# Rescheduling the last eight modulation blocks: half before the query products, half spread among them, with one later read of all eight

A Trainium2 kernel in raw Bass, reviewed for correctness before it was run.

## The reference

~~~python
import jax, jax.numpy as jnp
from jax import lax
import numpy as np
D_MODEL = 1024
BATCH = 1
SEQ = 128
DEPTH = 1
DEC_BATCH = 1
DEC_SEQ = 512
PAST_LEN = 128
GRID_W = 64
D_RNN = 1024
RNN_HEADS = 16
RNN_HB = D_RNN // RNN_HEADS
CONV_W = 4
RG_C = 8.0
D_POOL = 512
POOL_WINDOWS = (2, 4, 8, 16)
POOL_GROUPS = 4
POOL_GW = D_POOL // POOL_GROUPS
D_IN = 2 * D_RNN + D_POOL + 2 * D_MODEL
PEER_HEADS = 8
PEER_DKEY = 256
PEER_DHALF = PEER_DKEY // 2
N_KEYS = 128
N_EXPERTS = N_KEYS * N_KEYS
PEER_TOPK = 16
PEER_BLOCK = 128
EPS = 1e-6
POS_BASE = 10000.0
kernel_name = 'hybrid_rglru_pool_peer_flow_step'
def rmsnorm(x, g):
    xf = x.astype(jnp.float32)
    y = xf * lax.rsqrt(jnp.mean(xf * xf, axis=-1, keepdims=True) + EPS)
    return (y * g.astype(jnp.float32)).astype(x.dtype)
def grid_pos_embed(n_tokens, dtype):
    rows = n_tokens // GRID_W
    nq = D_MODEL // 4
    omega = 1.0 / (POS_BASE ** (jnp.arange(nq, dtype=jnp.float32) / nq))
    r = jnp.broadcast_to(jnp.arange(rows, dtype=jnp.float32)[:, None], (rows, GRID_W)).reshape(-1)
    col = jnp.broadcast_to(jnp.arange(GRID_W, dtype=jnp.float32)[None, :], (rows, GRID_W)).reshape(-1)
    er = r[:, None] * omega[None, :]
    ec = col[:, None] * omega[None, :]
    return jnp.concatenate([jnp.sin(er), jnp.cos(er), jnp.sin(ec), jnp.cos(ec)], axis=-1).astype(dtype)
def dwconv_centred(x, w, b):
    L = x.shape[1]
    xp = jnp.pad(x, ((0, 0), (CONV_W // 2, CONV_W - 1 - CONV_W // 2), (0, 0)))
    out = b
    for k in range(CONV_W):
        out = out + xp[:, k:k + L] * w[k]
    return out
def blockdiag(x, w, b):
    xh = x.reshape(x.shape[0], x.shape[1], RNN_HEADS, RNN_HB)
    return jnp.einsum('blhi,hij->blhj', xh, w).reshape(x.shape) + b
def linear_scan(a, b, h0):
    b = b.at[:, 0].add(a[:, 0] * h0)
    def combine(e1, e2):
        a1, b1 = e1
        a2, b2 = e2
        return a1 * a2, a2 * b1 + b2
    _, h = lax.associative_scan(combine, (a, b), axis=1)
    return h
def rglru_dir(x, wa, ba, wx, bx, lam, h0, reverse):
    xf = x.astype(jnp.float32)
    r = jax.nn.sigmoid(blockdiag(xf, wa.astype(jnp.float32), ba.astype(jnp.float32)))
    i = jax.nn.sigmoid(blockdiag(xf, wx.astype(jnp.float32), bx.astype(jnp.float32)))
    log_a = RG_C * r * jax.nn.log_sigmoid(lam.astype(jnp.float32))
    a = jnp.exp(log_a)
    bterm = jnp.sqrt(-jnp.expm1(2.0 * log_a)) * (i * xf)
    h0f = h0.astype(jnp.float32)
    if reverse:
        h = jnp.flip(linear_scan(jnp.flip(a, 1), jnp.flip(bterm, 1), h0f), 1)
        h_last = h[:, 0]
    else:
        h = linear_scan(a, bterm, h0f)
        h_last = h[:, -1]
    return h.astype(x.dtype), h_last.astype(x.dtype)
def pool_mix(x, pool_w, pool_b, pool_scale):
    B, L, _ = x.shape
    xf = x.astype(jnp.float32)
    cs = jnp.concatenate([jnp.zeros((B, 1, D_POOL), jnp.float32), jnp.cumsum(xf, axis=1)], axis=1)
    t = jnp.arange(L)
    outs = []
    for gi, w in enumerate(POOL_WINDOWS):
        lo = jnp.clip(t - w // 2, 0, L)
        hi = jnp.clip(t + w // 2, 0, L)
        csg = cs[..., gi * POOL_GW:(gi + 1) * POOL_GW]
        cnt = (hi - lo).astype(jnp.float32)[None, :, None]
        outs.append((csg[:, hi] - csg[:, lo]) / cnt)
    pooled = (jnp.concatenate(outs, axis=-1) - xf).astype(x.dtype)
    pg = pooled.reshape(B, L, POOL_GROUPS, POOL_GW)
    y = jnp.einsum('blgi,gij->blgj', pg, pool_w).reshape(B, L, D_POOL) + pool_b
    return y * pool_scale
def mixer(h, w_in, conv_w, conv_b, rg_wa, rg_ba, rg_wx, rg_bx, rg_lambda,
          w_up_rnn, pool_w, pool_b, pool_scale, w_up_pool, w_o, h0f, h0b):
    proj = h @ w_in
    s1, s2, s3, s4 = D_RNN, 2 * D_RNN, 2 * D_RNN + D_POOL, 2 * D_RNN + D_POOL + D_MODEL
    xr, yr, xp, ga, gb = proj[..., :s1], proj[..., s1:s2], proj[..., s2:s3], proj[..., s3:s4], proj[..., s4:]
    xr = dwconv_centred(xr, conv_w, conv_b)
    hf, sf = rglru_dir(xr, rg_wa[0], rg_ba[0], rg_wx[0], rg_bx[0], rg_lambda[0], h0f, False)
    hb, sb = rglru_dir(xr, rg_wa[1], rg_ba[1], rg_wx[1], rg_bx[1], rg_lambda[1], h0b, True)
    branch_a = ((hf + hb) * jax.nn.gelu(yr)) @ w_up_rnn
    branch_b = pool_mix(xp, pool_w, pool_b, pool_scale) @ w_up_pool
    merged = jax.nn.sigmoid(ga) * branch_a + jax.nn.sigmoid(gb) * branch_b
    return merged @ w_o, jnp.stack([sf, sb], axis=1)
def peer(h, wq, keys, u_tab, v_tab):
    B, L, D = h.shape
    T = B * L
    xt = h.reshape(T, D)
    q = (xt @ wq).reshape(T, PEER_HEADS, 2, PEER_DHALF)
    s = jnp.einsum('thpd,hpnd->thpn', q, keys).astype(jnp.float32)
    v1, i1 = lax.top_k(s[:, :, 0], PEER_TOPK)
    v2, i2 = lax.top_k(s[:, :, 1], PEER_TOPK)
    cand = (v1[..., :, None] + v2[..., None, :]).reshape(T, PEER_HEADS, PEER_TOPK * PEER_TOPK)
    sc, ci = lax.top_k(cand, PEER_TOPK)
    e = (jnp.take_along_axis(i1, ci // PEER_TOPK, axis=-1) * N_KEYS
         + jnp.take_along_axis(i2, ci % PEER_TOPK, axis=-1))
    g = jax.nn.softmax(sc, axis=-1).astype(h.dtype)
    nb = T // PEER_BLOCK
    hk = PEER_HEADS * PEER_TOPK
    def block(args):
        xb, eb, gbk = args
        ub = jnp.take(u_tab, eb, axis=0)
        act = jax.nn.gelu(jnp.einsum('cd,ced->ce', xb, ub))
        vb = jnp.take(v_tab, eb, axis=0)
        return jnp.einsum('ce,ced->cd', gbk * act, vb)
    out = lax.map(block, (xt.reshape(nb, PEER_BLOCK, D), e.reshape(nb, PEER_BLOCK, hk),
                          g.reshape(nb, PEER_BLOCK, hk)))
    return out.reshape(B, L, D)
def trunk_layer(x, mod, h0f, h0b, norm1_g, norm2_g, w_in, conv_w, conv_b, rg_wa, rg_ba, rg_wx, rg_bx,
                rg_lambda, w_up_rnn, pool_w, pool_b, pool_scale, w_up_pool, w_o,
                peer_wq, peer_keys, peer_u, peer_v):
    sh1, sc1, g1, sh2, sc2, g2 = jnp.split(mod.astype(x.dtype), 6, axis=-1)
    h = rmsnorm(x, norm1_g) * (1 + sc1) + sh1
    m, st = mixer(h, w_in, conv_w, conv_b, rg_wa, rg_ba, rg_wx, rg_bx, rg_lambda,
                  w_up_rnn, pool_w, pool_b, pool_scale, w_up_pool, w_o, h0f, h0b)
    x = x + g1 * m
    h = rmsnorm(x, norm2_g) * (1 + sc2) + sh2
    x = x + g2 * peer(h, peer_wq, peer_keys, peer_u, peer_v)
    return x, st
def setup_inputs(seed: int = 0) -> dict:
    key = jax.random.key(seed)
    ks = jax.random.split(key, 32)
    f32 = jnp.float32
    def nrm(k, shape, scale):
        return jax.random.normal(k, shape, f32) * scale
    a8 = jax.random.uniform(ks[14], (DEPTH, 2, D_RNN), f32, 0.9, 0.999)
    sig = a8 ** (1.0 / RG_C)
    rg_lambda = jnp.log(sig) - jnp.log1p(-sig)
    return {
        'x_prompt': nrm(ks[0], (BATCH, SEQ, D_MODEL), 1.0),
        'x_sample': nrm(ks[1], (DEC_BATCH, DEC_SEQ, D_MODEL), 1.0),
        'state_rglru': nrm(ks[2], (DEC_BATCH, DEPTH, 2, D_RNN), 0.5),
        'c': nrm(ks[3], (DEC_BATCH, D_MODEL), 1.0),
        'c_ctx': nrm(ks[4], (D_MODEL,), 1.0),
        'norm1_g': 1.0 + nrm(ks[5], (DEPTH, D_MODEL), 0.02),
        'norm2_g': 1.0 + nrm(ks[6], (DEPTH, D_MODEL), 0.02),
        'w_mod': nrm(ks[7], (DEPTH, D_MODEL, 6 * D_MODEL), D_MODEL ** -0.5),
        'b_mod': nrm(ks[8], (DEPTH, 6 * D_MODEL), 0.01),
        'w_in': nrm(ks[9], (DEPTH, D_MODEL, D_IN), D_MODEL ** -0.5),
        'conv_w': nrm(ks[10], (DEPTH, CONV_W, D_RNN), CONV_W ** -0.5),
        'conv_b': nrm(ks[11], (DEPTH, D_RNN), 0.01),
        'rg_wa': nrm(ks[12], (DEPTH, 2, RNN_HEADS, RNN_HB, RNN_HB), RNN_HB ** -0.5),
        'rg_ba': nrm(ks[13], (DEPTH, 2, D_RNN), 0.01),
        'rg_wx': nrm(ks[15], (DEPTH, 2, RNN_HEADS, RNN_HB, RNN_HB), RNN_HB ** -0.5),
        'rg_bx': nrm(ks[16], (DEPTH, 2, D_RNN), 0.01),
        'rg_lambda': rg_lambda,
        'w_up_rnn': nrm(ks[17], (DEPTH, D_RNN, D_MODEL), D_RNN ** -0.5),
        'pool_w': nrm(ks[18], (DEPTH, POOL_GROUPS, POOL_GW, POOL_GW), POOL_GW ** -0.5),
        'pool_b': nrm(ks[19], (DEPTH, D_POOL), 0.01),
        'pool_scale': 1.0 + nrm(ks[20], (DEPTH, D_POOL), 0.02),
        'w_up_pool': nrm(ks[21], (DEPTH, D_POOL, D_MODEL), D_POOL ** -0.5),
        'w_o': nrm(ks[22], (DEPTH, D_MODEL, D_MODEL), D_MODEL ** -0.5),
        'peer_wq': nrm(ks[23], (DEPTH, D_MODEL, PEER_HEADS * PEER_DKEY), D_MODEL ** -0.5),
        'peer_keys': nrm(ks[24], (DEPTH, PEER_HEADS, 2, N_KEYS, PEER_DHALF), PEER_DHALF ** -0.5),
        'peer_u': nrm(ks[25], (DEPTH, N_EXPERTS, D_MODEL), D_MODEL ** -0.5),
        'peer_v': nrm(ks[26], (DEPTH, N_EXPERTS, D_MODEL), 1.0),
        'final_g': 1.0 + nrm(ks[27], (D_MODEL,), 0.02),
    }
def reference(x_prompt, x_sample, state_rglru, c, c_ctx, norm1_g, norm2_g, w_mod, b_mod, w_in,
              conv_w, conv_b, rg_wa, rg_ba, rg_wx, rg_bx, rg_lambda, w_up_rnn, pool_w, pool_b,
              pool_scale, w_up_pool, w_o, peer_wq, peer_keys, peer_u, peer_v, final_g):
    xc = x_prompt
    xs = x_sample + grid_pos_embed(x_sample.shape[1], x_sample.dtype)[None]
    new_states = []
    for l in range(DEPTH):
        mod_ctx = (jax.nn.silu(c_ctx) @ w_mod[l] + b_mod[l])[None, None, :]
        mod_lat = (jax.nn.silu(c) @ w_mod[l] + b_mod[l])[:, None, :]
        h0 = jnp.zeros((xc.shape[0], D_RNN), xc.dtype)
        xc, st = trunk_layer(xc, mod_ctx, h0, h0, norm1_g[l], norm2_g[l], w_in[l], conv_w[l], conv_b[l],
                             rg_wa[l], rg_ba[l], rg_wx[l], rg_bx[l], rg_lambda[l], w_up_rnn[l], pool_w[l],
                             pool_b[l], pool_scale[l], w_up_pool[l], w_o[l], peer_wq[l], peer_keys[l],
                             peer_u[l], peer_v[l])
        new_states.append(st)
        xs, _ = trunk_layer(xs, mod_lat, state_rglru[:, l, 0], state_rglru[:, l, 1], norm1_g[l], norm2_g[l],
                            w_in[l], conv_w[l], conv_b[l], rg_wa[l], rg_ba[l], rg_wx[l], rg_bx[l],
                            rg_lambda[l], w_up_rnn[l], pool_w[l], pool_b[l], pool_scale[l], w_up_pool[l],
                            w_o[l], peer_wq[l], peer_keys[l], peer_u[l], peer_v[l])
    y_prompt = rmsnorm(xc, final_g)
    y_sample = rmsnorm(xs, final_g)
    new_state_rglru = jnp.stack(new_states, axis=1)
    return (y_prompt, y_sample, new_state_rglru)
_drawn_inputs = setup_inputs
def setup_inputs(seed=0):
    import zlib
    import numpy as np
    out = dict(_drawn_inputs(seed))
    spreads = {}
    factors = {'rg_ba': 32.162,
     'rg_bx': 16.334,
     'pool_b': 4.361,
     'pool_scale': 3.482,
     'final_g': 29.426,
     'conv_b': 2.73}
    for name, (base, spread) in spreads.items():
        noise = np.random.default_rng([zlib.crc32(name.encode()), seed]).standard_normal(out[name].shape)
        drawn = base * np.exp(spread * noise) if base else spread * noise
        out[name] = __import__('jax').numpy.asarray(drawn.astype(out[name].dtype))
    for name, factor in factors.items():
        out[name] = (out[name] * factor).astype(out[name].dtype)
    return out
~~~

## The kernel before

This version passed the check below.

Parts that the change does not touch are left out, as marked.

~~~python
import concourse.bass as bass
from concourse import mybir
D = 1024
KC = D // 128
TA, TB = 128, 512
T = TA + TB
HALF = T // 2
NT = T // 128
HEADS, TOPK, NKEY = 8, 16, 128
SLOTS = HEADS * TOPK
EPS = 1e-6
RAW, SPL, SBANKS = 4, 2, 2
GAP = 3
W = TA + GAP + TB + 1
WH = W // 2
PADX = 16
PW = PADX + TA + PADX + TB + PADX
BIG = -3.0e38
UR = 4
KS = 32
TD = TB - KS
C0 = TA + KS
U1, U2 = 68, 60
NG = SLOTS + KS * SLOTS // 128
D1 = 80
KEPT = 48
PAIRS = 112
V_N1, V_N2, V_BMOD, V_CW, V_CB, V_BA, V_BX, V_LAM, V_PB, V_PS, V_FG, V_ST, V_END = (
    0, 8, 16, 64, 96, 104, 120, 136, 152, 156, 160, 168, 184)
NB = 112
NE = 128
B_U, B_V = NB, NB + NE
def products():
    out = [("xp", 0), ("yr", 0), ("xp", 1), ("yr", 1), ("xp", 2), ("gb", 0), ("xp", 3), ("gb", 1), ("xr", 0), ("xr", 1)]
    for m in range(KC):
        out += beside(m)
    out += [("ga", m) for m in range(2, 6)]
    for m in range(KC):
        out.append(("upr", m))
        if m + 6 < KC:
            out.append(("ga", m + 6))
    return out + [("wo", m) for m in range(KC)] + [("wq", m) for m in range(16)]
def beside(m):
    if m == 0:
        return [("xr", 2), ("ga", 0), ("ga", 1), ("upp", 0)]
    if m < 6:
        return [("xr", m + 2), ("yr", m + 1), ("gb", m + 1), ("upp", m)]
    return [("yr", 7), ("gb", 7)] if m == 6 else [("upp", 6), ("upp", 7)]
def after(name, m):
    if name == "ga":
        return [14 + m] if m >= 2 else []
    if name == "upr":
        return [22 + m]
    if name == "wo":
        return [30 + 2 * m, 31 + 2 * m] if m < 2 else [32 + m]
    return []
def stream():
    out = [("mod", m) for m in range(RAW)]
    for name, m in products():
        out.append((name, m))
        out += [("mod", n) for n in after(name, m)]
        if (name, m) == ("wq", 1):
            out += [("mod", 40 + n) for n in range(8)]
    return out
G = {p: n for n, p in enumerate(products())}
POS = {p: n for n, p in enumerate(stream())}
def dram_block(name, m):
    if name == "mod":
        return m if m < 16 else 36 + 8 * ((m - 16) // 4) + 2 * ((m - 16) % 4) + 1
    base, step = {"xp": (16, 1), "xr": (20, 1), "yr": (28, 1), "ga": (36, 8), "upr": (38, 8), "gb": (40, 8),
                  "upp": (42, 8), "wo": (100, 1), "wq": (108, 1)}[name]
    return base + step * m
P_U = len(G)
P_V = P_U + NE
N_PAIR = P_U // 2
MODC = 416
def MODB(m):
    return 0 if 30 <= m < 40 else 1
S_H1, S_PB, S_A, S_MG, S_H2, S_END = 0, 8, 12, 20, 28, 36
def hold(eng, sem, value, settled):
    eng.wait_ge(sem, value)
    eng.sem_inc(settled, 1)
class Chain:
    def __init__(self, eng, sem, settled):
        self.eng, self.sem, self.settled, self.total, self.base, self.n, self.looping = eng, sem, settled, 0, 0, 0, False
    def enter(self, i, per):
        if not self.looping:
            self.total, self.looping = self.total + self.n, True
        self.base, self.n, self.per = i * per + self.total, 0, per
    def leave(self, times):
        assert self.n == self.per, (self.n, self.per)
        self.total += times * self.per
        self.base, self.n, self.looping = self.total, 0, False
    def link(self, ins):
        ins.then_inc(self.sem, 1)
        self.n += 1
    def wait(self):
        if isinstance(self.base, int):
            self.eng.wait_ge(self.sem, self.base + self.n)
        else:
            hold(self.eng, self.sem, self.base + self.n, self.settled)
    def step(self, ins):
        self.link(ins)
        self.wait()
def build(nc, xT, posT, cT, vecs_d, iota_d, invc_d, gw_d, pw_d, keys_d, wblk, ublk, u_tab, v_tab, ident_d, iota128_d, gel_d, gate_d, yT, st_out):
    f32, f32r, u32, bf16 = mybir.dt.float32, mybir.dt.float32r, mybir.dt.uint32, mybir.dt.bfloat16
    ALU, ACT, AX = mybir.AluOpType, mybir.ActivationFunctionType, mybir.AxisListType
    ds = bass.ds
    keep = []
    def sb(name, shape, dt=f32):
        g = nc.sbuf_tensor(name, shape, dt)
        t = g.__enter__()
        keep.append(g)
        return t
# ... lines 115 to 117 left out
    def sem(name):
        return nc.semaphore(name).__enter__()
# ... lines 120 to 132 left out
    csig = sb("csig", [128, KC * 2])
    mod = sb("mod", [128, 48, 2])
    scl1 = sb("scl1", [128, KC, 2])
    scl2 = sb("scl2", [128, KC, 2])
# ... lines 137 to 182 left out
    aLo = sb("aLo", [128, KC, T], f32r)
    sga = [sq[:, m % 2, :] if m < 2 or m >= 6 else sgaA[:, m - 2, :] for m in range(KC)]
    free_to(keys_mark)
    keysT = sb("keysT", [128, 16, NKEY])
# ... lines 187 to 196 left out
    CI = sb("CI", [128, 2, SLOTS], u32)
# ... lines 198 to 202 left out
    SC = sb("SC", [128, NT * SLOTS])
# ... lines 204 to 208 left out
    E = sb("E", [128, NG], u32)
# ... lines 210 to 219 left out
    P = [nc.psum_tensor(f"P{b}", [128, 2, 512], f32).__enter__() for b in range(4)]
    names = ("x_ld c_ld pos_ld small_ld keys_ld x_sv x_re tb_ready x_ready ones_ready csig_ready c_ready sq_done sq_used ms_ready std_ready norm_t "
# ... lines 222 to 225 left out
             "w_hi act_held eg_ready gel_free bank_free gmm_done oh_ready sm_ready tr2_done wf_ready "
             "whi_ready wlo_ready same_ready sum_done hi_first crow_mm crow_ready crow_tr mod_read").split()
    gel_st = [sem(f"gel_st{j}") for j in range(2)]
    gate_st = [sem(f"gate_st{j}") for j in range(2)]
# ... lines 230 to 243 left out
    NSMALL = 5
# ... lines 245 to 265 left out
    def _(sp_):
# ... lines 267 to 269 left out
        for n, (name, m) in enumerate(stream()):
            if n == RAW:
                for b in range(12):
                    if b == 4:
                        sp_.dma_start(x[:, :, :], xT).then_inc(s["x_ld"], 16)
                        sp_.dma_start(tb[:, :, 0:TB], posT).then_inc(s["pos_ld"], 16)
                    sp_.dma_start(modraw[:, b, :], wblk[dram_block("mod", RAW + b), :, :]).then_inc(mod_ld[b // 2], 16)
            if n == 6:
                for dst, src in ((invc[:, :, :], invc_d), (poolw[:, :, :], pw_d), (gw[:, :, :], gw_d),
# ... lines 279 to 288 left out
            if RAW <= n < 2 * RAW:
                sp_.wait_ge(s["crow_mm"], (n - RAW) // 2 + 1)
            elif n >= RAW:
                sp_.wait_ge(raw_used[j], n // RAW - 1)
            kk = 512 if name == "upp" else D
            sp_.dma_start(raw[:, j, 0:kk], wblk[dram_block(name, m), :, 0:kk]).then_inc(raw_ld[j], 16)
        with sp_.Fori(0, NE // RAW) as i:
# ... lines 296 to 336 left out
    def _(pool):
# ... lines 338 to 341 left out
        def low_of(name, m):
            g, r, kk = G[name, m], POS[name, m] % RAW, 512 if name == "upp" else D
            if g < 2:
                pool.wait_ge(s["hi_first"], g + 1)
            else:
                pool.wait_ge(s["w_hi"], g + 1)
            pool.tensor_tensor(wLo[:, g % 2, 0:kk], raw[:, r, 0:kk], wHi[:, g % 2, 0:kk].bitcast(f32),
# ... lines 349 to 396 left out
    def _(pe):
# ... lines 398 to 421 left out
        def modulation(m):
            n = POS["mod", m]
            pe.wait_ge(raw_ld[n % RAW], n // RAW * 16 + 16)
            for k in range(KC):
# ... lines 426 to 436 left out
        def modulation_rows(r):
            if r < 2:
                src = raw[:, 2 * r:2 * r + 2, :]
                for j in range(2 * r, 2 * r + 2):
                    pe.wait_ge(raw_ld[j], 16)
            else:
                src = modraw[:, 2 * r - 4:2 * r - 2, :]
                pe.wait_ge(mod_ld[r - 2], 32)
# ... lines 445 to 465 left out
        product("xp", 1, hHi, hLo)
        pool_matmul(0)
        product("yr", 1, hHi, hLo)
        product("xp", 2, hHi, hLo)
        pool_matmul(1)
        product("gb", 0, hHi, hLo)
        product("xp", 3, hHi, hLo)
        pool_matmul(2)
        product("gb", 1, hHi, hLo)
        product("xr", 0, hHi, hLo)
        pool_matmul(3)
        product("xr", 1, hHi, hLo)
        def gates(m, d):
            if d == 0:
                pe.wait_ge(s["conv_done"], m + 1)
            if m or d:
                pe.wait_ge(s["sig_done"], 2 * m + d)
            for kind in range(2):
                for h in range(2):
                    last = nc.tensor.matmul(P[2 + kind][:, h, 0:WH], gw[:, (d * 2 + kind) * 8 + m, :],
                                            xc[:, m % 2, h * WH:(h + 1) * WH], start=True, stop=True)
            last.then_inc(s["gates_done"], 1)
        for m in range(KC):
            gates(m, 0)
            for n, (name, b) in enumerate(beside(m)):
                if n == 1:
                    gates(m, 1)
                if name == "upp":
                    product(name, b, pbHi, pbLo, 4)
                else:
                    product(name, b, hHi, hLo)
        def modulations(name, m):
            for n in after(name, m):
                modulation(n)
        for m in range(2, 6):
            product("ga", m, hHi, hLo)
            if m == 2:
                pe.wait_ge(s["sig_done"], 2 * KC)
            modulations("ga", m)
        pe.wait_ge(s["lo_ready"], S_MG)
        for m in range(KC):
            product("upr", m, aHi, aLo)
            modulations("upr", m)
            if m + 6 < KC:
                product("ga", m + 6, hHi, hLo)
                modulations("ga", m + 6)
        for m in range(KC):
            product("wo", m, hHi, hLo, settled=S_MG if m == 0 else None)
            modulations("wo", m)
        norm_sum(1)
        pe.wait_ge(s["mod_read"], 1)
        for m in range(40, 48):
            modulation(m)
        pe.wait_ge(s["keys_ld"], 16)
        def scores(i, j):
            evicted(pe, "wq", i * 4 + j)
            if i * 4 + j < 2:
                pe.wait_ge(s["htok_ready"], j + 1)
            pr = 2 + j % 2
            if i * 4 + j >= 2:
                pe.wait_ge(s["S_ready"], i * 4 + j - 1)
            for t in range(NT):
                last = nc.tensor.matmul(P[pr][:, t // 4, (t % 4) * 128:(t % 4 + 1) * 128],
                                        qf[j % 2][:, t * 128:(t + 1) * 128],
                                        keysT[:, ds(i * 4 + j, 1), :].rearrange("p a n -> p (a n)"),
                                        start=True, stop=True)
            last.then_inc(s["score_done"], 1)
        def token_rows(n):
            if n:
                pe.wait_ge(s["mod_read"], 2)
            for k in range(KC):
                c0, c1 = ((0, TA), (TA, C0))[n]
                last = nc.tensor.transpose(P[2 + n][0:c1 - c0, k // 4, (k % 4) * 128:(k % 4 + 1) * 128],
                                           hs[:, k, c0:c1], ident[:, :])
            last.then_inc(s["tr_done"], 1)
        product("wq", 0, hHi, hLo, settled=S_H2)
        token_rows(0)
        for i in range(4):
            for j in range(4):
                if i * 4 + j < 15:
                    product("wq", i * 4 + j + 1, hHi, hLo)
                if i * 4 + j == 0:
                    token_rows(1)
                scores(i, j)
        pe.wait_ge(psum_free[0], N_PAIR)
        def expert_scores(i, n0, j):
            pe.wait_ge(raw_used[j], i + (B_U + n0) // 4)
            pe.wait_ge(s["gel_free"], i * 4 + (n0 + j + 1))
            for k in range(KC):
                for a, (w_, xs) in enumerate(((wHi, (hHi, hLo)), (wLo, (hHi,)))):
                    for b, x_ in enumerate(xs):
                        last = nc.tensor.matmul(P[0][:, j % 2, 0:TD], w_[:, j % 2, k * 128:(k + 1) * 128],
                                                x_[:, k, C0:T], start=(k == 0 and a == 0 and b == 0),
                                                stop=(k == KC - 1 and a == 1))
            last.then_inc(s["prod_done"], 1)
        with pe.Fori(0, U1 // 4) as i:
            for j in range(4):
                expert_scores(i, 0, j)
        pe.wait_ge(s["sm_ready"], 1)
        for t in range(4):
            for dst, src in ((P[1][:, 0, :], keysel[:, 0, :]), (P[1][:, 1, :], keysel[:, 1, :]), (P[3][:, 0, :], SC)):
                last = nc.tensor.transpose(dst[:, t * 128:(t + 1) * 128], src[:, (t + 1) * 128:(t + 2) * 128],
                                           ident[:, :])
        last.then_inc(s["tr2_done"], 1)
        with pe.Fori(0, U2 // 4) as i:
            for j in range(4):
                expert_scores(i, U1, j)
                for q in range(2):
                    pe.wait_ge(s["oh_ready"], i * 8 + (j * 2 + q + 1))
                    pe.wait_ge(s["bank_free"], i * 8 + (j * 2 + q + 1))
                    for n in range(4):
                        last = nc.tensor.matmul(P[1][:, q, n * 128:(n + 1) * 128], ohB[:, q, n, :], ohA[:, q, n, :],
                                                start=True, stop=True)
                    last.then_inc(s["gmm_done"], 1)
        def values(i, j, first=False, final=False):
            pe.wait_ge(raw_used[j], i + B_V // 4)
            pe.wait_ge(s["wlo_ready"], i * 4 + (j + 1))
            for k in range(KC):
                for a, (w_, xs) in enumerate(((wHi, (wfHi, wfLo)), (wLo, (wfHi,)))):
                    for b, x_ in enumerate(xs):
                        last = nc.tensor.matmul(P[k // 2][:, k % 2, 0:TD], w_[:, j % 2, k * 128:(k + 1) * 128],
# ... lines 587 to 608 left out
    def _(act):
# ... lines 610 to 620 left out
        def split(g):
            name, m = products()[g]
            n, kk = POS[name, m], 512 if name == "upp" else D
            act.wait_ge(raw_ld[n % RAW], n // RAW * 16 + 16)
            if g >= 2:
# ... lines 626 to 635 left out
        def normed(n, scl, sh0):
# ... lines 637 to 641 left out
            with act.Fori(0, KC) as k:
                act.wait_ge(s["norm_t"], k + (n * KC + 1))
                hk = hs[:, ds(k, 1), :].rearrange("p a n -> p (a n)")
                for g, (c0, c1) in enumerate(((0, TA), (TA, T))):
                    last = actf(hk[:, c0:c1], hk[:, c0:c1], ACT.Identity,
                                scale=scl[:, ds(k, 1), g:g + 1].rearrange("p a n -> p (a n)"),
                                bias=mod[:, ds(k + sh0, 1), g:g + 1].rearrange("p a n -> p (a n)"))
                last.then_inc(s["hF_ready"], 1)
                act.wait_ge(s["hF_ready"], k + (n * KC + 1))
                actf(hHi[:, ds(k, 1), :], hs[:, ds(k, 1), :], ACT.Copy).then_inc(s["hi_ready"], 1)
        act.sem_inc(s["w_hi"], 2)
        act.sem_inc(s["gel_free"], 2)
        act.sem_inc(s["bank_free"], 2)
        act.wait_ge(s["c_ld"], 48)
        actf(csig[:, :], cvec[:, :], ACT.Sigmoid).then_inc(s["csig_ready"], 1)
# ... lines 657 to 674 left out
        def pooled_out(m):
            if m == 0:
                act.wait_ge(s["x_sv"], 16)
            else:
                act.wait_ge(s["lo_ready"], S_PB + m)
            act.wait_ge(s["poolmm_done"], m + 1)
# ... lines 681 to 778 left out
        def q_out(j):
            if j < 14:
                split(G["wq", j] + 2)
            else:
                w_hi(G["wq", j] + 2, j % 2, B_U // RAW, j % 2)
            multiplied(act, "wq", j)
            if j >= 2:
                act.wait_ge(s["score_done"], j - 1)
            actf(qf[j % 2][:, :].rearrange("p (h n) -> p h n", h=2), P[j % 2][:, :, 0:HALF], ACT.Copy
                 ).then_inc(psum_free[j % 2], 1)
        def s_out(j):
            act.wait_ge(s["score_done"], j + 1)
            pr = 2 + j % 2
            S_ = score_of(j)
            actf(S_[:, 0:512], P[pr][:, 0, :], ACT.Copy)
            actf(S_[:, 512:640], P[pr][:, 1, 0:128], ACT.Copy).then_inc(s["S_ready"], 1)
        def token_rows(n):
            act.wait_ge(s["tr_done"], n + 1)
            if n == 0:
                last = actf(htok[:, :].rearrange("p (h n) -> p h n", h=2), P[2][:, :, :], ACT.Copy)
            else:
                for g in range(128 // KS):
                    last = actf(htok2[g * KS:(g + 1) * KS, :].rearrange("p (h n) -> p h n", h=2), P[3][0:KS, :, :], ACT.Copy)
# ... lines 802 to 836 left out
        def gates_out(t, half):
            if not isinstance(t, int):
                act.wait_ge(gate_st[half], t * 16)
                act.sem_inc(s["act_held"], 1)
            with act.Fori(0, 2) as i:
                for j in range(4):
# ... lines 843 to 873 left out
    def _(dve):
        V = nc.vector
        ch = Chain(dve, s["dve_c"], s["dve_held"])
        def los(n0, n, dst, hi, src):
            with dve.Fori(0, n) as k:
                dve.wait_ge(s["hi_ready"], k + (n0 + 1))
                V.tensor_tensor(dst[:, ds(k, 1), :], src[:, ds(k, 1), :], hi[:, ds(k, 1), :].bitcast(f32),
                                ALU.subtract).then_inc(s["lo_ready"], 1)
        def mods(m0, cnt):
            if m0:
                used(dve, "mod", m0 + cnt - 1)
            else:
                dve.wait_ge(s["crow_tr"], 1)
            for g in range(2):
                ch.link(V.tensor_tensor(mod[:, m0:m0 + cnt, g], P[3][:, MODB(m0), MODC + 2 * m0 + g:MODC + 2 * (m0 + cnt):2],
                                        vecs[:, V_BMOD + m0:V_BMOD + m0 + cnt], ALU.add))
            ch.wait()
        def scale(dst, m_sc, vg, ready):
            for g in range(2):
                last = V.scalar_tensor_tensor(out=dst[:, :, g], in0=mod[:, m_sc:m_sc + KC, g], scalar=1.0,
                                              in1=vecs[:, vg:vg + KC], op0=ALU.add, op1=ALU.mult)
            last.then_inc(ready, 1)
        def square_sum(n, k):
            c = n * KC + k
            dve.wait_ge(s["sq_done"], c + 1)
            if k == 0:
                V.tensor_copy(rstd[:, :], sq[:, k % 2, :]).then_inc(s["sq_used"], 1)
            else:
                dve.wait_ge(s["sq_used"], c)
                V.tensor_tensor(rstd[:, :], rstd[:, :], sq[:, k % 2, :], ALU.add).then_inc(s["sq_used"], 1)
# ... lines 904 to 947 left out
        for half in range(2):
            dve.wait_ge(s["crow_mm"], 4 * half + 4)
            V.tensor_copy(crow[:, half * 1024:(half + 1) * 1024].rearrange("p (b n) -> p b n", b=2), P[half][0:2, :, :]
                          ).then_inc(s["crow_ready"], 1)
        mods(0, 16)
        scale(scl1, 8, V_N1, s["mod_ready"])
        normed(0)
# ... lines 955 to 960 left out
        for m in range(4):
# ... lines 962 to 964 left out
            for lev in range(m + 1):
                a, b = (1, 0) if lev == 0 else (1 << (lev - 1), 1 << (lev - 1))
                if lev == 0:
                    ch.step(V.tensor_tensor(ps1[:, 1:PW], px[:, 0:PW - 1], px[:, 1:PW], ALU.add))
                    lo_, hi_ = 1, PW
                    src, dst = ps1, ps2
                else:
                    ch.step(V.tensor_tensor(dst[:, lo_ + a:hi_ - b], src[:, lo_:hi_ - a - b],
                                            src[:, lo_ + a + b:hi_], ALU.add))
# ... lines 974 to 1002 left out
        def direction(m, d):
# ... lines 1004 to 1013 left out
            for g, (c0, c1) in enumerate(((0, TA), (TA + GAP, TA + GAP + TB))):
                init = 0.0 if g == 0 else vecs[:, V_ST + d * 8 + m:V_ST + d * 8 + m + 1]
                if d == 0:
                    o_, a_, b_ = h[:, c0:c1], r[:, c0:c1], t_[:, c0:c1]
                elif c0 == 0:
                    o_, a_, b_ = h[:, c1 - 1::-1], r[:, c1 - 1::-1], t_[:, c1 - 1::-1]
                else:
                    o_, a_, b_ = h[:, c1 - 1:c0 - 1:-1], r[:, c1 - 1:c0 - 1:-1], t_[:, c1 - 1:c0 - 1:-1]
                last = V.tensor_tensor_scan(out=o_, data0=a_, data1=b_, initial=init, op0=ALU.mult, op1=ALU.add)
            last.then_inc(s["dir_done"], 1)
            dve.wait_ge(s["dir_done"], 2 * m + d + 1)
            e = TA - 1 if d == 0 else 0
            ins = V.tensor_copy(stfin[:, d, m:m + 1], h[:, e:e + 1])
            if m == KC - 1 and d == 1:
# ... lines 1028 to 1036 left out
            if 1 <= m < 7:
                pooled_gate(m - 1)
            for d in range(2):
                direction(m, d)
            for (c0, c1, o) in ((0, TA, 0), (TA, T, GAP)):
                last = V.tensor_tensor(hs[:, m, c0:c1], hdir[0][:, c0 + o:c1 + o], hdir[1][:, c0 + o:c1 + o], ALU.add)
            ch.step(last)
            evicted(dve, "yr", m)
            V.tensor_tensor(hs[:, m, :], hs[:, m, :], gy[:, m % 2, :], ALU.mult).then_inc(s["a_ready"], 1)
        dve.wait_ge(s["a_ready"], KC)
        los(S_A, KC, aLo, aHi, hs)
        pooled_gate(KC - 2)
        pooled_gate(KC - 1)
        dve.wait_ge(s["tb_ready"], KC)
        dve.wait_ge(s["lo_ready"], S_MG)
        def merged_low(k):
            dve.wait_ge(s["hi_ready"], S_MG + k + 1)
            V.tensor_tensor(hLo[:, k, :], hs[:, k, :], hHi[:, k, :].bitcast(f32), ALU.subtract
                            ).then_inc(s["lo_ready"], 1)
        for m in range(KC):
            g = G["upr", m]
            evicted(dve, "ga", m)
            multiplied(dve, "upr", m)
            V.tensor_tensor(hs[:, m, :].rearrange("p (h n) -> p h n", h=2), P[g % 2][:, :, 0:HALF],
                            sga[m].rearrange("p (h n) -> p h n", h=2), ALU.mult).then_inc(psum_free[g % 2], 1)
            evicted(dve, "upr", m)
            V.tensor_tensor(hs[:, m, :], hs[:, m, :], tb[:, m, :], ALU.add).then_inc(s["merged_ready"], 1)
            if m >= 3:
                merged_low(m - 3)
        for k in range(KC - 3, KC):
            merged_low(k)
        mods(16, 14)
        dve.sem_inc(s["mod_read"], 1)
        dve.wait_ge(s["x_re"], 16)
        for m in range(KC):
            pr = G["wo", m] % 2
            multiplied(dve, "wo", m)
            for (c0, c1, g) in ((0, TA, 0), (TA, HALF, 1), (HALF, T, 1)):
                h = c0 // HALF
                last = V.scalar_tensor_tensor(out=x[:, m, c0:c1], in0=P[pr][:, h, c0 - h * HALF:c1 - h * HALF],
                                              scalar=mod[:, 16 + m, g:g + 1], in1=x[:, m, c0:c1],
                                              op0=ALU.mult, op1=ALU.add)
            last.then_inc(psum_free[pr], 1)
            if m:
                square_sum(1, m - 1)
        square_sum(1, KC - 1)
        inv_rms(1)
        mods(30, 10)
        scale(scl2, 32, V_N2, s["mod_ready"])
        normed(1)
        los(S_H2, KC, hLo, hHi, hs)
        mods(40, 8)
        dve.sem_inc(s["mod_read"], 1)
        keysel4 = keysel[:, :, :].rearrange("p a (t c) -> p a t c", t=NT)
        def scores_of(h, t, p):
            return score_of(2 * h + p)[:, t * NKEY:(t + 1) * NKEY]
        def place(h, t, k0):
            c = t * SLOTS + h * TOPK + k0
            return SC[:, c:c + 8]
        def search(n, now, before):
            if now is not None:
                h, t = now
                v, ix = v16[:, n % 2, :, :], i16[:, t % 2, :, h * TOPK:(h + 1) * TOPK]
                for p in range(2):
                    last = V.max(v[:, p, 0:8], scores_of(h, t, p))
            if before is not None:
                hb, tb_ = before
                cx = CI[:, tb_ % 2, hb * TOPK:(hb + 1) * TOPK]
                last = V.max(place(hb, tb_, 0), cand[:, :])
            ch.step(last)
            if now is not None:
                for p in range(2):
                    V.max_index(ix[:, p, 0:8], v[:, p, 0:8], scores_of(h, t, p))
                for p in range(2):
                    last = V.match_replace(sw[:, p, :], v[:, p, 0:8], scores_of(h, t, p), BIG)
            if before is not None:
                V.max_index(cx[:, 0:8], place(hb, tb_, 0), cand[:, :])
                last = V.match_replace(cand2[:, :], place(hb, tb_, 0), cand[:, :], BIG)
            ch.step(last)
            if now is not None:
                for p in range(2):
                    last = V.max(v[:, p, 8:16], sw[:, p, :])
            if before is not None:
                last = V.max(place(hb, tb_, 8), cand2[:, :])
            ch.step(last)
            if now is not None:
                for p in range(2):
                    last = V.max_index(ix[:, p, 8:16], v[:, p, 8:16], sw[:, p, :])
            if before is not None:
                last = V.max_index(cx[:, 8:16], place(hb, tb_, 8), cand2[:, :])
            if now is not None:
                for (a0, a1, bs, c0) in ((0, 4, TOPK, 0), (4, TOPK, 4, 64)):
                    na = a1 - a0
                    last = V.tensor_tensor(cand[:, c0:c0 + na * bs].rearrange("p (a b) -> p a b", a=na),
                                           v[:, 0, a0:a1].unsqueeze(2).broadcast_to([128, na, bs]),
                                           v[:, 1, 0:bs].unsqueeze(1).broadcast_to([128, na, bs]), ALU.add)
            ch.step(last)
        def dots(i, per, n, vec):
            dve.wait_ge(row_ld[n % UR], i * (per // UR * 16) + (n // UR * 16 + 16))
            V.scalar_tensor_tensor(out=rows[:, n % UR, :], in0=rows[:, n % UR, :], scalar=1.0, in1=vec[:, :],
                                   op0=ALU.mult, op1=ALU.mult, accum_out=actv[:, ds(i * per + n, 1)]
                                   ).then_inc(s["row_free"], 1)
        dotted = [0, 0]
        def early_dots(n):
# ... lines 1141 to 1150 left out
            ch.step(V.tensor_scalar(abf[:, 1, :], abf[:, 1, :], 3.0, -192.0, ALU.mult, ALU.add))
            ch.step(V.scalar_tensor_tensor(out=abf[:, 1, :], in0=abf[:, 0, :], scalar=64.0, in1=abf[:, 1, :],
                                           op0=ALU.is_ge, op1=ALU.mult))
            ch.step(V.tensor_tensor(ab[:, 1, :], abf[:, 0, :], abf[:, 1, :], ALU.add))
            early_dots(1)
            V.tensor_scalar(ab[:, 0, :], ab[:, 1, :], 4, None, ALU.logical_shift_right)
            ch.step(V.tensor_scalar(ab[:, 1, :], ab[:, 1, :], 15, None, ALU.bitwise_and))
            ch.step(V.tensor_copy(abf[:, :, :], ab[:, :, :]))
            oh3 = oh[:, :, :].rearrange("p a (c b) -> p (a c) b", b=TOPK)
            ch.step(V.tensor_tensor(oh3, abf[:, :, :].rearrange("p a c -> p (a c)").unsqueeze(2).broadcast_to(
                [128, 2 * SLOTS, TOPK]), iota16[:, :].unsqueeze(1).broadcast_to([128, 2 * SLOTS, TOPK]), ALU.is_equal))
            early_dots(1)
            o4 = oh[:, :, :].rearrange("p a (h k b) -> p (a h) k b", h=HEADS, k=TOPK)
            i4 = i1b[:, :, :].rearrange("p a (h b) -> p (a h) b", h=HEADS).unsqueeze(2).broadcast_to(
                [128, 2 * HEADS, TOPK, TOPK])
            ch.step(V.tensor_tensor(o4, o4, i4, ALU.mult))
            early_dots(1)
            for p in range(2):
                ins = V.tensor_reduce(keysel4[:, p, t, :], oh[:, p, :].rearrange("p (c b) -> p c b", b=TOPK),
                                      AX.X, ALU.add)
            ins.then_inc(s["head_done"], 1)
        def row_numbers(t):
            dve.wait_ge(s["head_done"], t + 1)
            if t == 0:
                last = V.scalar_tensor_tensor(out=E[:, 0:SLOTS], in0=keysel[:, 0, 0:SLOTS], scalar=float(NKEY),
                                              in1=keysel[:, 1, 0:SLOTS], op0=ALU.mult, op1=ALU.add)
            else:
                for g in range(128 // KS):
                    c = SLOTS + g * KS
                    last = V.scalar_tensor_tensor(out=E[g * KS:(g + 1) * KS, SLOTS:NG], in0=keysel[0:KS, 0, c:c + KS],
                                                  scalar=float(NKEY), in1=keysel[0:KS, 1, c:c + KS], op0=ALU.mult, op1=ALU.add)
            last.then_inc(s["e_ready"], 1)
        units = [(h, t) for h in range(4) for t in range(2)] + [(h, 0) for h in range(4, HEADS)]
        units += [(h, 1) for h in range(4, HEADS)] + [(h, t) for t in range(2, NT) for h in range(HEADS)]
        before, heads = None, 0
        for n, unit in enumerate(units + [None]):
            if unit is not None and unit[0] >= heads:
                heads = unit[0] + 1
                dve.wait_ge(s["S_ready"], 2 * heads)
            search(n, unit, before)
            if before is not None and before[0] == HEADS - 1:
                select(before[1])
                if before[1] < 2:
                    row_numbers(before[1])
                if before[1] == 0:
                    dve.sem_inc(s["row_free"], UR)
                    dotted[1] = 72
            elif n < len(units):
                early_dots(3)
            before = unit
        early_dots(72)
        dve.wait_ge(s["head_done"], NT)
        sc3 = SC[:, :].rearrange("p (g k) -> p g k", k=TOPK)
        scm3 = SCm.rearrange("p (g k) -> p g k", k=TOPK)
        V.tensor_tensor(scm3, sc3, sc3[:, :, 0:1].broadcast_to([128, NT * HEADS, TOPK]), ALU.subtract
                        ).then_inc(s["scm_ready"], 1)
        dotted[1] = D1
        early_dots(4)
        dve.wait_ge(s["exp_ready"], 1)
        ch.step(V.tensor_reduce(den[:, :], sc3, AX.X, ALU.add))
        ch.step(V.reciprocal(den[:, :], den[:, :]))
        V.tensor_tensor(sc3, sc3, den[:, :].unsqueeze(2).broadcast_to([128, NT * HEADS, TOPK]), ALU.mult
                        ).then_inc(s["sm_ready"], 1)
        early_dots(4)
        dve.wait_ge(s["sm_ready"], 1)
        for g in range(128 // KS):
            last = V.tensor_copy(SC2[g * KS:(g + 1) * KS, :], SC[0:KS, SLOTS + g * KS:SLOTS + (g + 1) * KS])
        ch.step(last)
        dve.wait_ge(s["tr2_done"], 1)
        V.tensor_copy(keysel[:, :, TA:T], P[1][:, :, :])
        ch.step(V.tensor_copy(SC[:, TA:T], P[3][:, 0, :]))
        def low(i, per, prod, n):
            dve.wait_ge(s["w_hi"], i * per + (prod + n + 1))
            V.tensor_tensor(wLo[:, n % 2, :], raw[:, n % 4, :], wHi[:, n % 2, :].bitcast(f32), ALU.subtract
                            ).then_inc(raw_used[n % 4], 1)
        def one_hots(i, vec, final=False):
            for b in range(12):
                for q in range(2):
                    dve.wait_ge(s["bank_free"], i * 24 + (b * 2 + q + 1))
                    c = i * 96 + (C0 + b * 8 + q * 4)
                    V.tensor_tensor(ohB[:, q, :, :], iota128[:, :].unsqueeze(1).broadcast_to([128, 4, 128]),
                                    keysel[:, 1:2, ds(c, 4)].rearrange("p a n -> p (a n)").unsqueeze(2).broadcast_to(
                                        [128, 4, 128]), ALU.is_equal)
                    for n in range(4):
                        last = V.tensor_scalar(ohA[:, q, n, :], iota128[:, :],
                                               keysel[:, 0:1, ds(c + n, 1)].rearrange("p a n -> p (a n)"),
                                               SC[:, ds(c + n, 1)], ALU.is_equal, ALU.mult)
                    last.then_inc(s["oh_ready"], 1)
                for g in range(b * 4 // 3, (b + 1) * 4 // 3):
                    dots(i, 16, D1 + g, vec)
                if not (final and b >= 10):
                    low(i, 12, P_U + U1, b + 2)
        low(0, 0, P_U + U1, 0)
        low(0, 0, P_U + U1, 1)
        with dve.Fori(0, 3) as i:
            one_hots(i, htok)
        one_hots(3, htok2)
        one_hots(4, htok2, final=True)
        dve.wait_ge(s["row_free"], NG + UR)
        dve.wait_ge(s["bank_free"], 2 + 2 * U2)
        V.memset(accB[:, :], 0.0).then_inc(s["act_ready"], 1)
        V.memset(acc2[:, :], 0.0)
        ch.link(V.memset(acc[:, :], 0.0))
# ... lines 1254 to 1261 left out
        def weighs(i, c):
            weigh(i, c + c // 4, acc if c % 2 == 0 else accB, wgt[:, ds(i * 16 + c, 1)])
            if c % 4 == 3:
                weigh(i, c + c // 4 + 1, acc2, wgt[:, ds(i * 4 + (SLOTS + c // 4), 1)])
# ... lines 1266 to 1291 left out
        for k in range(KC):
            last = V.scalar_tensor_tensor(out=x[:, k, C0:T], in0=P[k // 2][:, k % 2, 0:TD], scalar=mod[:, 40 + k, 1:2],
                                          in1=x[:, k, C0:T], op0=ALU.mult, op1=ALU.add)
        last.then_inc(s["x3_ready"], 1)
        dve.wait_ge(s["accT_done"], 1)
        for k in range(KC):
            last = V.scalar_tensor_tensor(out=x[:, k, 0:TA], in0=P[0][:, k // 4, (k % 4) * 128:(k % 4 + 1) * 128],
                                          scalar=mod[:, 40 + k, 0:1], in1=x[:, k, 0:TA], op0=ALU.mult, op1=ALU.add)
            last = V.scalar_tensor_tensor(out=x[:, k, TA:C0], in0=P[1][:, 0, k * KS:(k + 1) * KS],
                                          scalar=mod[:, 40 + k, 1:2], in1=x[:, k, TA:C0], op0=ALU.mult, op1=ALU.add)
        last.then_inc(s["x3_ready"], 1)
        for k in range(KC):
# ... lines 1304 to 1311 left out
def layout(inputs):
# ... lines 1313 to 1317 left out
    def blocks(w, order=None):
        K, M = w.shape
# ... lines 1320 to 1326 left out
    cc = np.tile(np.arange(gridw, dtype=np.float32), TB // gridw)
# ... lines 1328 to 1364 left out
def kernel(**inputs):
# ... lines 1366 to 1371 left out
    args = [nc.dram_tensor("in_" + n, a.shape, f32, kind="ExternalInput").ap() for n, a in arrays.items()]
    args.append(nc.dram_tensor("gel_scratch", (NE, 128, TB), f32, kind="Internal").ap())
    args.append(nc.dram_tensor("gate_scratch", (NE, 128, TB), f32, kind="Internal").ap())
    args.append(nc.dram_tensor("yT", (128, KC, T), f32, kind="ExternalOutput").ap())
    args.append(nc.dram_tensor("st", (128, 2, KC), f32, kind="ExternalOutput").ap())
# ... lines 1377 to 1382 left out
~~~

## The change

The modulation columns 40 to 47 (the gate on the PEER output) are needed only at the end of the kernel, so they need not all hold up the query products. Four blocks stay ahead of `wq` 0. The other four are streamed between later `wq` blocks and multiplied inside `scores`, where the tensor engine has slack. The vector engine reads all eight from PSUM after the top-k search instead of before it, which also removes the second `mod_read` handshake.

~~~diff
--- before.py
+++ after.py
@@ -52,16 +52,21 @@
     if name == "upr":
         return [22 + m]
     if name == "wo":
         return [30 + 2 * m, 31 + 2 * m] if m < 2 else [32 + m]
+    if name == "wq":
+        return [43 + m // 2] if m in (2, 4, 6, 8) else []
     return []
 def stream():
     out = [("mod", m) for m in range(RAW)]
     for name, m in products():
         out.append((name, m))
-        out += [("mod", n) for n in after(name, m)]
         if (name, m) == ("wq", 1):
-            out += [("mod", 40 + n) for n in range(8)]
+            out += [("mod", 40 + n) for n in range(4)]
+        if name != "wq":
+            out += [("mod", n) for n in after(name, m)]
+        elif m >= 2:
+            out += [("mod", n) for n in after(name, m - 1)]
     return out
 G = {p: n for n, p in enumerate(products())}
 POS = {p: n for n, p in enumerate(stream())}
 def dram_block(name, m):
@@ -513,9 +518,9 @@
             product("wo", m, hHi, hLo, settled=S_MG if m == 0 else None)
             modulations("wo", m)
         norm_sum(1)
         pe.wait_ge(s["mod_read"], 1)
-        for m in range(40, 48):
+        for m in range(40, 44):
             modulation(m)
         pe.wait_ge(s["keys_ld"], 16)
         def scores(i, j):
             evicted(pe, "wq", i * 4 + j)
@@ -523,17 +528,17 @@
                 pe.wait_ge(s["htok_ready"], j + 1)
             pr = 2 + j % 2
             if i * 4 + j >= 2:
                 pe.wait_ge(s["S_ready"], i * 4 + j - 1)
+            if j % 2:
+                modulations("wq", i * 4 + j + 1)
             for t in range(NT):
                 last = nc.tensor.matmul(P[pr][:, t // 4, (t % 4) * 128:(t % 4 + 1) * 128],
                                         qf[j % 2][:, t * 128:(t + 1) * 128],
                                         keysT[:, ds(i * 4 + j, 1), :].rearrange("p a n -> p (a n)"),
                                         start=True, stop=True)
             last.then_inc(s["score_done"], 1)
         def token_rows(n):
-            if n:
-                pe.wait_ge(s["mod_read"], 2)
             for k in range(KC):
                 c0, c1 = ((0, TA), (TA, C0))[n]
                 last = nc.tensor.transpose(P[2 + n][0:c1 - c0, k // 4, (k % 4) * 128:(k % 4 + 1) * 128],
                                            hs[:, k, c0:c1], ident[:, :])
@@ -1084,10 +1089,8 @@
         mods(30, 10)
         scale(scl2, 32, V_N2, s["mod_ready"])
         normed(1)
         los(S_H2, KC, hLo, hHi, hs)
-        mods(40, 8)
-        dve.sem_inc(s["mod_read"], 1)
         keysel4 = keysel[:, :, :].rearrange("p a (t c) -> p a t c", t=NT)
         def scores_of(h, t, p):
             return score_of(2 * h + p)[:, t * NKEY:(t + 1) * NKEY]
         def place(h, t, k0):
@@ -1198,8 +1201,9 @@
             elif n < len(units):
                 early_dots(3)
             before = unit
         early_dots(72)
+        mods(40, 8)
         dve.wait_ge(s["head_done"], NT)
         sc3 = SC[:, :].rearrange("p (g k) -> p g k", k=TOPK)
         scm3 = SCm.rearrange("p (g k) -> p g k", k=TOPK)
         V.tensor_tensor(scm3, sc3, sc3[:, :, 0:1].broadcast_to([128, NT * HEADS, TOPK]), ALU.subtract
~~~

## The check

The check is the build for the chip, then a run in the instruction-level simulator with its race detector on. The run must end, and the outputs must be finite and agree with the reference within bounds. The ways it can end:

A. it passes
B. a data race: two accesses to the same memory (SBUF, PSUM or DRAM) that nothing orders, a PSUM bank conflict among them
C. a semaphore race: a wait that different increments can meet, or an increment or clear that is not ordered with a wait and can change what the wait sees
D. deadlock or hang: instructions wait on each other for ever, whether the build finds the cycle, the simulator stops, or the run times out
E. NaN or inf turns up in an output or on the way
F. wrong values: finite, but they differ from the reference by more than the check allows
G. a read of memory that was never written or still holds another tile's data, or an access out of bounds
H. the build refuses the kernel: no space, an operand or instruction that the hardware rules do not allow, or a check of the builder such as low-precision accumulation
I. the chip stops the program with an error

## The review, before the run

**PSUM home of the moved columns (least trust).** `mods` reads `P[3][:, MODB(m0), MODC + 2 * m0 + g:...]`. For m = 40..47, `MODB` is 1 and `MODC + 2*40` is 496. The eight blocks therefore occupy `P[3][:, 1, 496:512]` on all 128 partitions, and blocks 40..43 occupy 496:504. They must survive from `modulation(m)` until `mods(40, 8)`, which now follows `early_dots(72)`.

PE writes to P[3] in that interval:
- `scores` with odd j writes bank 0 fully and bank 1 columns 0:128 (t = 4). That does not overlap. `start=True` clears only the accumulate bits of the bank, not data (the Trainium skill, "PSUM — Partial Sum Buffer"), and each modulation group finishes before the next start.
- `token_rows(1)` writes `P[2 + n][0:c1 - c0, k // 4, (k % 4) * 128:(k % 4 + 1) * 128]` with n = 1, c0 = 128, c1 = 160. At k = 7 this is `P[3][0:32, 1, 384:512]`, which covers 496:512 on partitions 0..31.

PE order is `for m in range(40, 44): modulation(m)`, then `product("wq", 0)`, `token_rows(0)`, `product("wq", 1)`, `token_rows(1)`. The transposes therefore land on top of finished blocks 40..43. The removed `pe.wait_ge(s["mod_read"], 2)` kept them behind the DVE read. Now nothing reads the columns first, and blocks 40..43 are not recomputed. Blocks 44..47 come at `scores` 1, 3, 5 and 7, after the transposes, and survive.

**Effect.** On partitions 0..31, `mod[:, 40:44, g]` becomes `b_mod` plus `hs[112 + 2*(m-40) + g, 7, 128 + partition]`, a finite normalised activation of order one. It replaces the PEER gate for 128 of 1024 channels, in both token groups. The final `scalar_tensor_tensor` lines multiply the PEER sum by `mod[:, 40 + k, ...]`. With `peer_v` at scale 1 the error in x is a sizeable fraction of x. Renormalisation then spreads a smaller error to the other channels.

**Would it show as a race?** Both writes are PE instructions in program order. The DVE read follows `used(dve, "mod", 47)` and `S_ready` 16, both after `token_rows(1)`. Everything is ordered, so the detector has nothing to report. The bytes are written, so there is no NaN.

**Bank conflicts on P[3].** `modulation(44)` in `scores` 1 follows `htok_ready` 2, so ACT has finished reading the transposes. 45, 46 and 47 follow `S_ready` 2, 4 and 6, so the previous odd `s_out` is done. The late DVE read precedes `sm_ready`, which guards the next P[3] transposes. Dropping the wait creates no conflict with `mods(30, 10)`, since that read precedes `S_H2` on DVE. Safe.

**Raw ring.** The total is 36 mods + 76 products = 112 = `NB`, unchanged. With wq0 at 88: wq1 89, mod40..43 90..93, wq2 94, wq3 95, mod44 96, wq4 97, wq5 98, mod45 99, wq6 100, wq7 101, mod46 102, wq8 103, wq9 104, mod47 105, wq10..15 106..111. From wq10 on, the positions are as before, so the handover at `B_U` holds.

**Deadlock.** mod44 needs mod42 consumed, which is done before wq0. wq6 needs mod44, used in `scores` 1. wq8 needs mod45 (`scores` 3), wq10 needs mod46 (`scores` 5), wq13 needs mod47 (`scores` 7). Each is consumed before PE needs the dependent product. mod45, 46 and 47 need wq3, wq5 and wq7 consumed; those products precede `scores` 3, 5 and 7. No cycle.

**Semaphores.** Reuse of each raw slot serialises the `raw_used` increments, so the DVE wait for block 47 has one meaning, and PE order covers 40..46. `mod_read` now reaches 1 and its one visible waiter asks for 1. `modulations("wq", i * 4 + j + 1)` on odd j calls 2, 4, 6 and 8 once each, matching `after`.

**Build.** No new shapes, dtypes or allocations.

Chances: A 3%, B 3%, C 1%, D 2%, E 0.5%, F 89%, G 0.5%, H 0.5%, I 0.5%.

Forecast: F

## The result

The version gave wrong values.

~~~text
output 0 (1, 128, 1024): relative error 1.572e-01 (under 2e-2 is asked for); farthest at (0, 52, 262): -16.93157958984375 for 72.68394470214844
output 1 (1, 512, 1024): relative error 1.568e-01 (under 2e-2 is asked for); farthest at (0, 502, 262): 211.27247619628906 for 9.220769882202148
output 2 (1, 1, 2, 1024): relative error 1.682e-06 (under 2e-2 is asked for); farthest at (0, 0, 1, 511): -8.91975212097168 for -8.919710159301758
~~~

## Why

**The fault.** The eight moved blocks stay in PSUM until `mods(40, 8)` reads `P[3][:, MODB(m0), MODC + 2 * m0 + g:MODC + 2 * (m0 + cnt):2]`. `MODB(40)` is 1 and 416 + 80 = 496. Blocks 40 to 47 therefore occupy bank 1, columns 496 to 511, on all 128 partitions, with blocks 40 to 43 in columns 496 to 503.

On the tensor engine, `for m in range(40, 44): modulation(m)` runs first. Then come `product("wq", 0, ...)`, `token_rows(0)`, `product("wq", 1, ...)` and `token_rows(1)`. The last writes `P[2 + n][0:c1 - c0, k // 4, (k % 4) * 128:(k % 4 + 1) * 128]` with n = 1 and 32 token rows. For k = 7 that is `P[3][0:32, 1, 384:512]`. It overwrites finished blocks 40 to 43 on partitions 0 to 31.

Before the change, the vector engine read the columns right after `los(S_H2, KC, hLo, hHi, hs)`, and `pe.wait_ge(s["mod_read"], 2)` held the transposes back. The change deletes that wait and moves the read behind `early_dots(72)`. Blocks 44 to 47 are multiplied in `scores` 1, 3, 5 and 7, after the transposes, and are not hit.

**From there to the message.** On partitions 0 to 31, `mod[:, 40:44, g]` becomes `b_mod` plus `hs[112 + 2*(m-40) + g, 7, 128 + partition]`. These finite values scale the PEER sum through `scalar=mod[:, 40 + k, ...]` for both token groups. That is 4 × 32 = 128 of 1024 channels.

Outputs 0 and 1 are both farthest off at channel 262. `token_rows` lays a token row out as k * 128 + partition. In that order 262 is k = 2, partition 6, which is block 42 and inside the overwritten part. Output 2 is correct because the states are finished before these gates are used.

As a rough check, if the message's relative error is a ratio of norms, 0.157 over all channels would need about 0.157 / sqrt(1/8) = 0.44 within an eighth of them. A wrong gate can plausibly give that.

All accesses are ordered: both writes are on one engine, and the read follows `S_ready` 16. The bytes are written. So neither the race detector nor the NaN check has anything to report.

**A repair.** None is shown. One that the code supports, not run, has three parts:
- Put `mods(40, 4)` and `dve.sem_inc(s["mod_read"], 1)` back after `los(S_H2, ...)`.
- Put `if n: pe.wait_ge(s["mod_read"], 2)` back in `token_rows`.
- Make the late call `mods(44, 4)`.

The first part takes blocks 40 to 43 out before they are overwritten. The second orders the transposes after that read; without it the two would race. The third keeps the late call from reading the overwritten columns again. This removes the cause and keeps the new order of the blocks, but it brings the second `mod_read` handshake back.

Restoring the wait alone would not help. `mod_read` would reach only 1, and PE would wait for ever.

Running blocks 40 to 43 after `token_rows(1)` is doubtful. `q_out(0)` begins with the split of `wq` 2 at position 94. Its raw slot is that of block 40 at position 90, so block 40 must be consumed before ACT leaves that step. Yet block 40 would then have to wait until ACT has read the transposes out of `P[3]`, and the order of these two ACT steps is in lines left out.

**Lines not involved.** The edits to `after` and `stream` keep 112 positions. The `modulations("wq", ...)` call in `scores` places blocks 44 to 47 safely.

**Not settled.** The message gives one farthest element per output, not a map of wrong channels. The code that unpacks `yT` is left out, so the channel order is inferred from `token_rows`. A second, smaller error is not excluded by a run.

## On a chip

Yes, by the code: the chip would overwrite the same columns and give wrong outputs with no error. The Trainium skill's "PSUM — Partial Sum Buffer" states that matmuls start and complete in program order, so the transposes, issued later on the same engine, land on top of the finished blocks.

## The review in hindsight

The forecast and the cause were right. The deciding step was to compute the home of the moved columns, 496 to 511 of bank 1, and list every PE write to `P[3]` between `modulation(m)` and the late read. That led to "At k = 7 this is `P[3][0:32, 1, 384:512]`, which covers 496:512 on partitions 0..31."

The review then asked which blocks come before the transposes and which after. That separated 40 to 43 from 44 to 47 and gave the count of 128 channels. Channel 262, the farthest in outputs 0 and 1, lies in that set.

The choice among letters also held. The review noted that both writes are on PE and that the read is ordered after them, which excluded a race. It noted that the bytes are written and finite, which excluded NaN. The position table for the raw ring closed the deadlock suspicion with numbers. No real flaw was found.

## What to carry to other kernels

When the read of a PSUM region is moved later, list every write to that bank between the producer and the new place of the read, with real columns and partitions, including writes by the producing engine itself. A semaphore wait that is deleted because the read it waited for has moved may also have kept a later writer off data still waiting to be read. Here both writes were tensor-engine instructions in program order and the read waited for both, so the race detector had nothing to report and the comparison with the reference showed the fault.
